# A change to a kernel

A Trainium2 kernel in raw Bass. Each change is traced through the code before it is run; then its result is given, and at the end why.

## The inputs

From the reference program:

~~~python
D_MODEL = 1024
BATCH = 1
SEQ = 1024
DEPTH = 1
DEC_BATCH = 1
DEC_SEQ = 64
PAST_LEN = 1024
CHUNK = 64
NORM_EPS = 1e-6
LOG_FLOOR = 1e-30
HG_HEADS = 4
HG_DK = 128
HG_DV = 128
HG_KW = HG_HEADS * HG_DK
HG_W = HG_HEADS * HG_DV
GLA_HEADS = 4
GLA_DK = 64
GLA_DV = 128
GLA_KW = GLA_HEADS * GLA_DK
GLA_W = GLA_HEADS * GLA_DV
GLA_GATE_RANK = 16
GLA_GATE_NORM = 16.0
IN_SPLITS = (HG_KW, HG_KW, HG_W, HG_W, GLA_KW, GLA_KW, GLA_W, GLA_W, GLA_GATE_RANK, D_MODEL, D_MODEL)
IN_COLS = sum(IN_SPLITS)
N_GROUPS = 4
EXPERTS_PER_GROUP = 8
N_EXPERTS = N_GROUPS * EXPERTS_PER_GROUP
TOPK_IN_GROUP = 2
D_EXPERT = 512
MOE_BLOCK = 128
kernel_name = 'hybrid_hgrn2_gla_hmoe_stream_step'
_drawn_inputs = setup_inputs
def setup_inputs(seed: int = 0) -> dict:
    key = jax.random.key(seed)
    ks = jax.random.split(key, 32)
    f32 = jnp.float32
    def nrm(k, shape, scale):
        return jax.random.normal(k, shape, f32) * scale
    D = D_MODEL
    return {
        'x_prompt': nrm(ks[0], (BATCH, SEQ, D), 1.0),
        'x_sample': nrm(ks[1], (DEC_BATCH, DEC_SEQ, D), 1.0),
        'c_prompt': nrm(ks[2], (BATCH, D), 1.0),
        'c_sample': nrm(ks[3], (DEC_BATCH, D), 1.0),
        'state_hgrn': nrm(ks[4], (DEPTH, DEC_BATCH, HG_HEADS, HG_DK, HG_DV), 0.5),
        'state_gla': nrm(ks[5], (DEPTH, DEC_BATCH, GLA_HEADS, GLA_DK, GLA_DV), 2.0),
        'w_ada': nrm(ks[6], (DEPTH, D, 6 * D), 0.5 * D ** -0.5),
        'b_ada': nrm(ks[7], (DEPTH, 6 * D), 0.02),
        'norm_mix': 1.0 + nrm(ks[8], (DEPTH, D), 0.02),
        'norm_ffn': 1.0 + nrm(ks[9], (DEPTH, D), 0.02),
        'w_in': nrm(ks[10], (DEPTH, D, IN_COLS), D ** -0.5),
        'hg_lb': nrm(ks[11], (DEPTH, HG_KW), 0.5),
        'hg_onorm': 1.0 + nrm(ks[12], (DEPTH, HG_DV), 0.02),
        'w_gk2': nrm(ks[13], (DEPTH, GLA_GATE_RANK, GLA_KW), GLA_GATE_RANK ** -0.5),
        'b_gk': nrm(ks[14], (DEPTH, GLA_KW), 0.1),
        'gla_onorm': 1.0 + nrm(ks[15], (DEPTH, GLA_DV), 0.02),
        'w_br_a': nrm(ks[16], (DEPTH, HG_W, D), HG_W ** -0.5),
        'w_br_b': nrm(ks[17], (DEPTH, GLA_W, D), GLA_W ** -0.5),
        'w_out': nrm(ks[18], (DEPTH, D, D), D ** -0.5),
        'w_rg': nrm(ks[19], (DEPTH, D, N_GROUPS), D ** -0.5),
        'b_rg': nrm(ks[20], (DEPTH, N_GROUPS), 0.01),
        'w_re': nrm(ks[21], (DEPTH, D, N_EXPERTS), D ** -0.5),
        'b_re': nrm(ks[22], (DEPTH, N_EXPERTS), 0.01),
        'w_e_gate': nrm(ks[23], (DEPTH, N_EXPERTS, D, D_EXPERT), D ** -0.5),
        'w_e_up': nrm(ks[24], (DEPTH, N_EXPERTS, D, D_EXPERT), D ** -0.5),
        'w_e_down': nrm(ks[25], (DEPTH, N_EXPERTS, D_EXPERT, D), D_EXPERT ** -0.5),
        'norm_final': 1.0 + nrm(ks[26], (D,), 0.02),
    }
def setup_inputs(seed=0):
    import zlib
    import numpy as np
    out = dict(_drawn_inputs(seed))
    spreads = {}
    factors = {'state_hgrn': 8.0,
     'norm_ffn': 5.388,
     'hg_onorm': 8.0,
     'gla_onorm': 8.0,
     'b_rg': 8.0,
     'b_re': 8.0,
     'norm_final': 2.776}
    for name, (base, spread) in spreads.items():
        noise = np.random.default_rng([zlib.crc32(name.encode()), seed]).standard_normal(out[name].shape)
        drawn = base * np.exp(spread * noise) if base else spread * noise
        out[name] = __import__('jax').numpy.asarray(drawn.astype(out[name].dtype))
    for name, factor in factors.items():
        out[name] = (out[name] * factor).astype(out[name].dtype)
    return out
~~~

## The kernel

This version passes the check below. Parts that the changes do not touch are left out, as marked.

~~~python
from contextlib import ExitStack
from dataclasses import dataclass
from typing import Callable
import numpy as np
import concourse.bass as bass
from concourse import mybir
F32 = mybir.dt.float32
F32R = mybir.dt.float32r
BF16 = mybir.dt.bfloat16
I32 = mybir.dt.int32
U32 = mybir.dt.uint32
ALU = mybir.AluOpType
ACT = mybir.ActivationFunctionType
AX = mybir.AxisListType
P = 128
D = 1024
KD = D // P
T_PROMPT = 1024
T_SAMPLE = 64
T = T_PROMPT + T_SAMPLE
# ... lines 21 to 32 left out
NL = len(HALVES)
START = 20
MERGED_AT = 229344 - 8 * KD * T
# ... lines 36 to 46 left out
class Stage:
# ... lines 48 to 51 left out
        return self
    def __exit__(self, *a):
        return self.ctx.__exit__(*a)
# ... lines 55 to 60 stand in the diff
        return self.ctx.enter_context(self.nc.psum_tensor(f"{self.name}_psum_{name}", shape, dtype))
    def sem(self, name):
        s = self.nc.alloc_semaphore(f"{self.name}_{name}")
        self.sems.append(s)
        return s
# ... lines 66 to 69 left out
    def block(self):
        self.held = self.sem("held")
        self.ctx.callback(self.clear)
        return self.ctx.enter_context(self.nc.Block())
    def clear(self):
# ... lines 75 to 79 left out
def split_matmul(nc, out, lhs, rhs, start, stop):
    nc.tensor.matmul(out, lhs[0], rhs[0], start=start, stop=False)
    nc.tensor.matmul(out, lhs[0], rhs[1], start=False, stop=False)
    return nc.tensor.matmul(out, lhs[1], rhs[0], start=False, stop=stop)
# ... lines 84 to 101 left out
def condition(nc, a, s, h, h_hi, h_lo, ident, eps, spaces):
# ... lines 103 to 119 left out
    c_cols, stat, scale, shift = spaces["c_cols"], spaces["stat"], spaces["scale"], spaces["shift"]
# ... lines 121 to 135 left out
    h_full, hi_done, lo_done = s.sem("h_full"), s.sem("hi_done"), s.sem("lo_done")
# ... lines 137 to 146 left out
    def loads(sp):
# ... lines 148 to 165 left out
    def set_up(pool):
        nc.gpsimd.memset(ident[:], 0.0).then_inc(zeroed, 1)
        nc.gpsimd.memset(eps[:, :], EPS).then_inc(eps_ready, 1)
        nc.gpsimd.memset(stat[:, :, :], 1.0).then_inc(rows_zero, 1)
# ... lines 170 to 173 left out
    def round_channels(pool, i):
# ... lines 175 to 180 left out
        nc.gpsimd.tensor_copy(h_hi[:, k, c0:c0 + n], hf[i % NHF][:, 0:n]).then_inc(hi_done, 1)
    def square(act, t):
# ... lines 183 to 188 left out
        nc.scalar.activation(junk[t % 2][0:n, :], x[t][0:n, :], ACT.Square, scale=float(D) ** -0.5,
                             accum_out=stat[0:n, 0, t:t + 1]).then_inc(sumsq, 1)
    def root(act, i):
        ta, tb = GROUPS[i]
        act.wait_ge(sumsq, tb)
        nc.scalar.activation(stat[:, 1, ta:tb], stat[:, 0, ta:tb], ACT.Ln, bias=eps[:, :]).then_inc(rstd_act, 1)
        act.wait_ge(rstd_act, 2 * i + 1)
        nc.scalar.activation(stat[:, 2, ta:tb], stat[:, 1, ta:tb], ACT.Exp, scale=-0.5).then_inc(rstd_act, 1)
    def keep_turned_act(act, t):
        t0, n = TILES[t]
        act.wait_ge(x_turned, t + 1)
        nc.scalar.activation(xT[:, 0:KD // 2, t0:t0 + n], p_x[t % 2][:, 0:KD // 2, 0:n], ACT.Copy).then_inc(turned_act, 1)
# ... lines 201 to 233 left out
    def affine(act, part, blocks=(0, HK)):
        half, c = divmod(part, len(COLS))
        act.wait_ge(affine_ready, half + 1)
        act.wait_ge(turned_dve if half else turned_act, TILES_OF[c])
        for i in range(part * HK + blocks[0], part * HK + blocks[1]):
            k = PIECES[i][0]
            if i >= NHF:
                act.wait_ge(lo_done, i - NHF + 1)
# ... lines 242 to 246 left out
        V = nc.vector
# ... lines 248 to 250 left out
        V.scalar_tensor_tensor(out=q[3], in0=q[0], scalar=EPS, in1=q[2], op0=ALU.add, op1=ALU.mult).then_inc(rstd_dve, 1)
        dve.wait_ge(rstd_dve, 3 * i + 1)
        V.scalar_tensor_tensor(out=q[4], in0=q[3], scalar=-0.5, in1=q[2], op0=ALU.mult, op1=ALU.mult).then_inc(rstd_dve, 1)
        dve.wait_ge(rstd_dve, 3 * i + 2)
        V.scalar_tensor_tensor(out=q[5], in0=q[4], scalar=1.5, in1=q[2], op0=ALU.add, op1=ALU.mult).then_inc(rstd_dve, 1)
# ... lines 256 to 281 left out
    def prepare(dve):
        V = nc.vector
        dve.wait_ge(c_act, 3)
        V.scalar_tensor_tensor(out=c_tmp[:, :], in0=small[0:2 * KD, :], scalar=0.0, in1=c_tmp[:, :],
                               op0=ALU.min, op1=ALU.subtract).then_inc(c_dve, 1)
# ... lines 287 to 327 left out
    def low_channels(dve, i):
# ... lines 329 to 331 left out
        nc.vector.tensor_tensor(h_lo[:, k, c0:c0 + n], hf[i % NHF][:, 0:n], h_hi[:, k, c0:c0 + n].bitcast(F32),
                                ALU.subtract).then_inc(lo_done, 1)
# ... lines 334 to 370 left out
    return Conditioning(loads=loads, more_loads=more_loads, last_rows=last_rows, full_rows=full_rows, set_up=set_up, round_channels=round_channels, normalise=normalise,
                        prepare=prepare, keep_ada=keep_ada, set_affine=set_affine, low_channels=low_channels,
                        turn_rows=turn_rows, turn=turn, ada=ada, turn_mod=turn_mod, sems=[turned_act, turned_dve, lo_done, sumsq])
def mixers(nc, a, h, h_hi, h_lo, m_hi, m_lo, merged, ident, mod_d, mix_d, gate_d, outs, consts, ahead):
    UNITS = [("gla", 0), ("gla", 1), ("hg", 0), ("hg", 1), ("hg", 2), ("hg", 3)]
    NU, NC = len(UNITS), len(COLS)
# ... lines 377 to 393 left out
    def first(u):
# ... lines 395 to 414 left out
    loads = [b for b, c in order if c == 0 and b[1] != "logit"]
# ... lines 416 to 421 left out
    with Stage(nc, "x") as s:
        ones, mean, filled_in = s.sb("ones", [P, P]), s.sb("mean", [P, P]), s.sem("filled_in")
        w = s.sb("w", [P, 2, KD, P])
        w_hi, w_lo = s.sb("w_hi", [P, 2, KD, P], F32R), s.sb("w_lo", [P, 2, KD, P], F32R)
# ... lines 426 to 430 left out
        diag, sc = s.sb("diag", [P, 2, NL, 64]), s.sb("sc", [P, 2, P])
# ... lines 432 to 435 left out
        assert nc.sbuf_base <= MERGED_AT
# ... lines 437 to 441 left out
        late_mod = s.sb("late_mod", [P, KD, P])
        spaces = {"c_cols": s.sb("c_cols", [P, KD, 2]), "scale": s.sb("scale", [P, KD, 2]), "shift": s.sb("shift", [P, KD, 2]),
# ... lines 444 to 451 stand in the diff
        w_hi_done, w_lo_done = s.sem("w_hi_done"), s.sem("w_lo_done")
        proj_done, proj_kept = s.sem("proj_done"), s.sem("proj_kept")
# ... lines 454 to 469 left out
        a_done, b_done_m, a_gated, b_gated, piece_done = (
            s.sem("a_done"), s.sem("b_done_m"), s.sem("a_gated"), s.sem("b_gated"), s.sem("piece_done"))
        m_hi_done, m_lo_done = s.sem("m_hi_done"), s.sem("m_lo_done")
# ... lines 473 to 483 left out
        LATE_FIRST, LATE_CHUNKS = 2 * D // 512, {3: (0, 3), 4: (3, 6), 5: (6, 8)}
# ... lines 485 to 491 left out
        w_out = a["w_out"].rearrange("l (k p) c -> p (l k) c", p=P)
        NB, LAST, MIX_ROWS = KD // 2, HG_HEADS - 1, [4, 5, 6, 7, 0, 1, 2]
# ... lines 494 to 500 left out
        def _(sp):
            cond.loads(sp)
            col = column(*loads[0])
            sp.dma_start(w[:, 0], w_cols[:, :, col:col + P]).then_inc(w_in[0], 16)
# ... lines 505 to 510 left out
            for n, (u, name) in list(enumerate(loads))[1:]:
# ... lines 512 to 514 left out
                sp.dma_start(w[:, n % 2], w_cols[:, :, col:col + P]).then_inc(w_in[n % 2], 16)
# ... lines 516 to 529 left out
            def branch_weights(i):
                n = len(loads) + i
                sp.wait_ge(w_lo_done, n - 1)
                for half in range(2):
                    sp.dma_start(w[:, n % 2, half * NB:(half + 1) * NB], w_branch[half][:, :, i * P:(i + 1) * P]).then_inc(w_in[n % 2], 16)
# ... lines 535 to 548 left out
            for n, row in enumerate(MIX_ROWS):
# ... lines 550 to 556 left out
            for i in range(3, KD):
# ... lines 558 to 560 left out
                if i == 3:
                    sp.wait_ge(o_kept, J0[NU])
                    sp.wait_ge(state_ready, NU * (NT + 1))
# ... lines 564 to 569 stand in the diff
            cond.set_up(pool)
            nc.gpsimd.memset(ones[:, :], 1.0).then_inc(filled_in, 1)
            nc.gpsimd.memset(mean[:, :], 1.0 / P).then_inc(filled_in, 1)
            for n in range(len(loads)):
                reach(pool, w_in[n % 2], 16 * (n // 2 + 1))
                if n >= 2:
                    reach(pool, proj_done, place[loads[n - 2], NC - 1] + 1)
                nc.gpsimd.tensor_copy(w_hi[:, n % 2], w[:, n % 2]).then_inc(w_hi_done, 1)
                if n == 0:
                    for i in range(2 * NC * NB):
                        cond.round_channels(pool, i)
                        if i == 2 * NB - 1:
# ... lines 582 to 584 left out
                            nc.gpsimd.tensor_tensor(lr_both[:, :, RANK:2 * RANK], lr_w[:, :, :], lr_both[:, :, 0:RANK].bitcast(F32),
                                                    ALU.subtract).then_inc(lr_split, 1)
            def branch_high(i):
                n = len(loads) + i
                pool.wait_ge(w_in[n % 2], 16 * (len(loads) // 2 + 2 * (i // 2 + 1)))
                if i < 2:
                    pool.wait_ge(proj_done, place[loads[n - 2], NC - 1] + 1)
                else:
                    pool.wait_ge(a_done, (i - 1) * NC)
                nc.gpsimd.tensor_copy(w_hi[:, n % 2], w[:, n % 2]).then_inc(w_hi_done, 1)
# ... lines 595 to 602 left out
        def _(pe):
            def project(u, name, c):
                c0, n = COLS[c]
                e = place[(u, name), c]
                reach(pe, proj_kept, e - 1)
                if name == "logit":
                    i = UNITS[u][1]
                    nc.tensor.matmul(p_proj[:, e % 2, 0:n], gk2[:, i * P:(i + 1) * P], lr[:, c0:c0 + n],
                                     start=True, stop=True).then_inc(proj_done, 1)
                    return
                i = load_no[u, name]
                if c == 0:
                    reach(pe, w_lo_done, i + 1)
                for k_ in range(KD):
                    m = split_matmul(nc, p_proj[:, e % 2, 0:n], (w_hi[:, i % 2, k_, :], w_lo[:, i % 2, k_, :]),
                                     (h_hi[:, k_, c0:c0 + n], h_lo[:, k_, c0:c0 + n]), k_ == 0, k_ == KD - 1)
                m.then_inc(proj_done, 1)
            def late_ada(u, name, c):
                for p in late_at.get((u, name, c), ()):
                    j, q_ = divmod(p, 4)
                    at = (1 + j - LATE_CHUNKS[u][0]) * P
# ... lines 624 to 654 left out
            def outputs(u, j):
# ... lines 656 to 671 left out
                nc.tensor.matmul(po, vt[:, :], sc[:, j % 2, 0:n], start=False, stop=True).then_inc(o_done, 1)
# ... lines 673 to 692 left out
            def branch_b(i, c):
                pe.wait_ge(w_lo_done, len(loads) + i + 1)
                if i:
                    pe.wait_ge(b_gated, (i - 1) * NC + c + 1)
# ... lines 697 to 705 left out
            def branch_a(i, c, rows):
                if i:
                    pe.wait_ge(a_gated, (i - 1) * NC + c + 1)
# ... lines 709 to 719 left out
            def first_block(half, c):
                c0, n = COLS[c]
                out = p_proj[:, c, 0:n] if c < 2 else p_sc[:, 0, 0:n]
                for i in range(NB):
                    k_ = half * NB + i
# ... lines 725 to 739 left out
            pe.wait_ge(w_lo_done, 1)
# ... lines 741 to 764 left out
            for u in range(NU):
# ... lines 766 to 783 left out
                for j in range(NS[u]):
# ... lines 785 to 788 left out
                    for (of, name), c in filled(u, j):
                        project(of, name, c)
# ... lines 791 to 801 left out
                branch_a(0, c, [LAST])
            for i in range(1, KD):
                for c in range(NC):
# ... lines 805 to 810 stand in the diff
            def keep(u, name, c):
                c0, n = COLS[c]
                e = place[(u, name), c]
# ... lines 814 to 821 left out
                bank = p_sc[:, 0] if (u, name, c) == (0, "k", 2) else p_proj[:, e % 2]
# ... lines 823 to 825 left out
                if name == "logit":
                    i = UNITS[u][1]
                    nc.scalar.activation(dst[:, c0:c0 + n], bank[:, 0:n], ACT.Identity, bias=b_gk[:, i:i + 1]).then_inc(proj_kept, 1)
                elif name == "q" and not HG[u]:
                    nc.scalar.activation(dst[:, c0:c0 + n], bank[:, 0:n], ACT.Copy, scale=float(GLA_DK) ** -0.5).then_inc(proj_kept, 1)
                else:
                    nc.scalar.activation(dst[:, c0:c0 + n], bank[:, 0:n], ACT.Copy).then_inc(proj_kept, 1)
# ... lines 833 to 903 left out
            def keep_output(u, j):
# ... lines 905 to 907 left out
                nc.scalar.activation(v[sub][:, t0:t0 + n], p_o[:, j % 2, 0:n], ACT.Copy).then_inc(o_kept, 1)
            def keep_tok(u, i):
# ... lines 910 to 912 left out
                nc.scalar.activation(tok[0:n, i % 2, 0:1 + SUB[u], :], p_tok[0:n, 0:(1 + SUB[u]) * P].rearrange("p (a c) -> p a c", c=P),
                                     ACT.Copy).then_inc(tok_kept, 1)
# ... lines 915 to 939 left out
            for c, (c0, n) in enumerate(COLS):
                reach(act, lr_done, c + 1)
                low = p_sc[0:2 * RANK, 1, 0:n] if c == 0 else p_o[0:2 * RANK, c - 1, 0:n]
                nc.scalar.activation(lr[:, c0:c0 + n], low, ACT.Copy).then_inc(lr_kept, 1)
# ... lines 944 to 950 left out
            for u in range(NU):
# ... lines 952 to 1049 left out
                for j in range(NS[u]):
# ... lines 1051 to 1064 left out
                    if not HG[u]:
                        if 0 <= j - filled_by(u, "x2") < 3:
                            gate_x_part(u, 2, j - filled_by(u, "x2"))
                        if j == filled_by(u, "x2") + 4:
# ... lines 1069 to 1072 left out
            for c, (c0, n) in enumerate(COLS):
# ... lines 1074 to 1077 left out
            for c, (c0, n) in enumerate(COLS):
                act.wait_ge(last_ready, c + 1)
                nc.scalar.activation(h_hi[:, LAST, c0:c0 + n], v[0][:, c0:c0 + n], ACT.Copy).then_inc(last_hi, 1)
            gate_x_out(u, NX[u] - 1)
            states_out(u)
            for i in range(KD):
                for c, (c0, n) in enumerate(COLS):
                    if i + 1 == KD:
                        act.wait_ge(piece_done, i * NC + c + 1)
                        nc.scalar.activation(m_hi[:, i, c0:c0 + n], merged[:, i, c0:c0 + n], ACT.Copy).then_inc(m_hi_done, 1)
# ... lines 1088 to 1093 stand in the diff
            V = nc.vector
            def decay_log(u):
                reach(dve, z_act, 3 * u + 3)
                V.scalar_tensor_tensor(out=t1[:, :], in0=(k[u % 2] if HG[u] else b)[:, :], scalar=0.0, in1=t1[:, :],
                                       op0=ALU.min, op1=ALU.subtract).then_inc(z_dve, 1)
            def decay_bound(u):
                kk = k[u % 2]
                reach(dve, z_dve, 3 * u + 1)
                if HG[u]:
                    V.tensor_tensor(kk[:, :], t1[:, :], kk[:, :], ALU.subtract).then_inc(z_dve, 1)
# ... lines 1104 to 1113 left out
            def level_diff(u, l):
# ... lines 1115 to 1118 left out
                V.tensor_tensor(ll[:, :, 0, :], r, bb[:, :, 0, :], ALU.subtract).then_inc(lev_diff, 1)
                V.tensor_tensor(ll[:, :, 1, :], bb[:, :, 1, :], r, ALU.subtract).then_inc(lev_diff, 1)
            def ends_diff(u):
                for c0, n, m in ((0, P, NT), (T_PROMPT, T_SAMPLE, 1)):
                    bb = b[:, c0:c0 + n * m].rearrange("p (m n) -> p m n", n=n)
                    V.tensor_tensor(ke[:, c0:c0 + n * m].rearrange("p (m n) -> p m n", n=n),
                                    bb[:, :, n - 1:n].broadcast_to([P, m, n]), bb, ALU.subtract).then_inc(ke_diff, 1)
            def query_low(u):
                reach(dve, q_act, 4 * N_HG[u] + 3)
                V.scalar_tensor_tensor(out=qe[:, :], in0=q[:, :], scalar=0.0, in1=qe[:, :],
                                       op0=ALU.min, op1=ALU.subtract).then_inc(q_dve, 1)
# ... lines 1130 to 1148 left out
            def gate_x(u, n_):
                xi = G0[u] + n_
                reach(dve, x_act, 4 * xi + 3)
                V.scalar_tensor_tensor(out=x[xi % 2][:, :], in0=x[xi % 2][:, :], scalar=0.0, in1=tg[:, :],
                                       op0=ALU.min, op1=ALU.subtract).then_inc(x_dve, 1)
            def gate_g(u, sub):
                reach(dve, g_act, 4 * (H0[u] + sub) + 3)
                V.scalar_tensor_tensor(out=tg[:, :], in0=g[sub][:, :], scalar=0.0, in1=tg[:, :],
                                       op0=ALU.min, op1=ALU.subtract).then_inc(g_dve, 1)
# ... lines 1158 to 1168 left out
            def mask(u, j):
# ... lines 1170 to 1176 left out
                if n == P:
                    V.tensor_copy(sc[0:64, j % 2, 64:P], p_sc[0:64, j % 2, NL * 64:NL * 64 + 64]).then_inc(cross_ready, 1)
# ... lines 1179 to 1194 left out
            def next_low():
# ... lines 1196 to 1200 left out
                V.tensor_tensor(w_lo[:, n % 2], w[:, n % 2], w_hi[:, n % 2].bitcast(F32), ALU.subtract).then_inc(w_lo_done, 1)
                low_no += 1
            def mix_low(n):
                row = MIX_ROWS[n]
                dve.wait_ge(mix_hi_done, n + 1)
                V.tensor_tensor(h_lo[:, row, :], land[:, row, :], h_hi[:, row, :].bitcast(F32), ALU.subtract).then_inc(mix_lo_done, 1)
# ... lines 1207 to 1217 left out
            def last_low(c):
                c0, n = COLS[c]
                dve.wait_ge(last_hi, c + 1)
                V.tensor_tensor(h_lo[:, LAST, c0:c0 + n], v[0][:, c0:c0 + n], h_hi[:, LAST, c0:c0 + n].bitcast(F32),
                                ALU.subtract).then_inc(last_lo, 1)
            def gate_b(i, c):
                c0, n = COLS[c]
                dve.wait_ge(b_done_m, i * NC + c + 1)
                V.tensor_tensor(merged[:, i, c0:c0 + n], gates[i][1][:, c0:c0 + n], bank_b[c][:, 0:n], ALU.mult).then_inc(b_gated, 1)
            def gate_a(i, c):
# ... lines 1228 to 1230 left out
                V.tensor_tensor(part, gates[i][0][:, c0:c0 + n], bank_a[c][:, 0:n], ALU.mult).then_inc(a_gated, 1)
                dve.wait_ge(a_gated, i * NC + c + 1)
                V.tensor_tensor(merged[:, i, c0:c0 + n], merged[:, i, c0:c0 + n], part, ALU.add).then_inc(piece_done, 1)
            def merged_low(i, c0, n):
                dve.wait_ge(m_hi_done, i + 1 if n == T else i + 1 + [x for x, _ in COLS].index(c0))
                V.tensor_tensor(m_lo[:, i, c0:c0 + n], merged[:, i, c0:c0 + n], m_hi[:, i, c0:c0 + n].bitcast(F32),
                                ALU.subtract).then_inc(m_lo_done, 1)
            def keep_late(u):
# ... lines 1239 to 1241 left out
                for j in range(ja, jb):
                    at = (1 + j - ja) * P
# ... lines 1244 to 1254 left out
            V.memset(sc[:, :, :], 0.0).then_inc(sc_zero, 1)
# ... lines 1256 to 1259 left out
            for u in range(NU):
# ... lines 1261 to 1319 left out
                for j in range(NS[u]):
# ... lines 1321 to 1330 left out
                    if u + 1 < NU:
                        if j == filled_by(u, first(u + 1)[0]) + 3:
                            decay_log(u + 1)
                        if j == filled_by(u, first(u + 1)[0]) + 4:
                            decay_bound(u + 1)
                    if not HG[u] and j == filled_by(u, "x2") + 3:
# ... lines 1337 to 1350 left out
            for i in range(KD):
                dve.wait_ge(gate_in[i % 2], 32 * (i // 2 + 1))
                for c in range(NC):
# ... lines 1354 to 1359 stand in the diff
                        next_low()
                    if i + 1 == KD and c:
                        merged_low(i, *COLS[c - 1])
# ... lines 1363 to 1369 left out
    reach(eng, done, n0 + 3)
def out_router(nc, a, mod_d, x2_d, h2_d, m_hi, m_lo, ident, consts, route, early, ahead):
    NTT = NT + 1
# ... lines 1373 to 1394 stand in the diff
        h2_scaled, h2_ready, h2_turned, hT_ready, logits_done = (
            s.sem("h2_scaled"), s.sem("h2_ready"), s.sem("h2_turned"), s.sem("hT_ready"), s.sem("logits_done"))
        routed, gap_ready, gap_exp, diff_ready, ratio_ready = (
# ... lines 1398 to 1400 left out
        w_out = a["w_out"].rearrange("l (k p) c -> p (l k) c", p=P)
# ... lines 1402 to 1409 left out
        gmax, gsum, group, best, first, second, ratio, den, g8 = (scratch(NTT, 1) for _ in range(9))
# ... lines 1411 to 1419 left out
        def _(sp):
            sp.dma_start(h2[:, 0, 0:P], a["shapes"][:, NMASK + P + 4 * (NT + 1):]).then_inc(tri_in, 16)
            ROW_ORDER, PARTS = [(g, i) for g in range(2) for i in range(3)], (2, 4, 3)
            def mod_rows(g, i):
# ... lines 1424 to 1430 stand in the diff
                mod_rows(g, i)
            sp.dma_start(x2[:, 0, :], a["norm_ffn"].partition_broadcast(P)).then_inc(rows_in, 16)
            sp.dma_start(w_r[:, :, 0:4], a["w_rg"].rearrange("l (k p) c -> p (l k) c", p=P)).then_inc(small_in, 16)
            sp.dma_start(w_r[:, :, 4:36], a["w_re"].rearrange("l (k p) c -> p (l k) c", p=P)).then_inc(small_in, 16)
            sp.dma_start(b_r[:, 0:4], a["b_rg"].partition_broadcast(P)).then_inc(small_in, 16)
            sp.dma_start(b_r[:, 4:36], a["b_re"].partition_broadcast(P)).then_inc(small_in, 16)
            def store(t):
                t0, n = TILES[t]
                reach(sp, x2_ready, t + 1)
                sp.dma_start(x2_d[t0:t0 + n, :], x2[0:n, t % 2, :]).then_inc(x2_out[t % 2], 16)
                reach(sp, h2_ready, t + 1)
                sp.dma_start(h2_d[t0:t0 + n, :], h2[0:n, t % 2, :]).then_inc(h2_out[t % 2], 16)
# ... lines 1443 to 1449 left out
            def weights(i):
                part, e, half = weight_order()[i]
                sp.dma_start(weight_rows(early["w"][i], part), weight_view(a, part, e, half)).then_inc(early["w_in"][i], 16)
            reach(sp, m_done, NTT)
# ... lines 1454 to 1462 left out
        def _(pool):
            nc.gpsimd.memset(m_before[:, :], 0.0).then_inc(ready, 1)
            nc.gpsimd.memset(ones_b[:, :], 1.0).then_inc(ready, 1)
            pool.wait_ge(tri_in, 16)
            nc.gpsimd.tensor_copy(tri_b[:, :], h2[:, 0, 0:P]).then_inc(ready, 1)
            nc.gpsimd.memset(m_all[:, :], 0.0).then_inc(ready, 1)
            nc.gpsimd.memset(eid[:, :, :], 0.0).then_inc(ready, 1)
# ... lines 1470 to 1478 stand in the diff
                reach(act, x2_ready, t + 1)
                if t == 0:
# ... lines 1481 to 1485 left out
                nc.scalar.activation(h2[0:n, t % 2, :], x2[0:n, t % 2, :], ACT.Square, scale=float(D) ** -0.5,
# ... lines 1487 to 1491 left out
            def keep_turned(t):
# ... lines 1493 to 1496 left out
                nc.scalar.activation(hT[:, :, 0:n], p_h[:, :, 0:n], ACT.Copy).then_inc(hT_ready, 1)
# ... lines 1498 to 1510 left out
        def _(dve):
# ... lines 1512 to 1518 left out
            def residual(t):
# ... lines 1520 to 1523 left out
                V.tensor_tensor(x2[0:n, t % 2, :], p_m[0:n, t % 2, :], rows[0:n, g, 0, :], ALU.mult).then_inc(m_gated, 1)
                reach(dve, m_gated, t + 1)
                reach(dve, x_in[t % 2], 16 * (t // 2 + 1))
                V.tensor_tensor(x2[0:n, t % 2, :], x2[0:n, t % 2, :], x[0:n, t % 2, :], ALU.add).then_inc(x2_ready, 1)
            def norm(t):
# ... lines 1529 to 1535 left out
                V.tensor_tensor(h2[0:n, t % 2, :], h2[0:n, t % 2, :], rows[0:n, g, 2, :], ALU.add).then_inc(h2_ready, 1)
            def keep_logits(t):
                n = TILES[t][1]
                reach(dve, logits_done, t + 1)
                V.tensor_tensor(lg[0:n, t, :], p_l[0:n, 0:36], b_r[0:n, :], ALU.add).then_inc(logits_kept, 1)
            def choose(b):
# ... lines 1542 to 1578 left out
                V.tensor_tensor(of(m_tile), of(hot)[:, :, 0, :], of(hot)[:, :, 1, :], ALU.add).then_inc(hot_ready, 1)
# ... lines 1580 to 1593 left out
            def count_tiles(out, tb):
                step(V.tensor_reduce(counted, m_tile[:, 0:tb, :].rearrange("p t e -> p e t"), AX.X, ALU.add))
                step(V.tensor_copy(out, counted))
            def place(t):
# ... lines 1598 to 1600 left out
                for k in range(2):
                    V.tensor_scalar(at[0:n, t % 2, k, :], consts["slots"][0:n, :], pos[0:n, t, k:k + 1], None, ALU.is_equal)
                V.tensor_tensor(digits[0:n, t % 2], hot[0:n, t].unsqueeze(2).broadcast_to([n, 2, 2, NE]),
                                consts["digits"][0:n, t].unsqueeze(3).broadcast_to([n, 2, 2, NE]), ALU.mult).then_inc(at_ready, 1)
            def add_table(b):
                placed = p_r[:, 384:384 + 2 * NE].rearrange("p (a e) -> p a e", e=NE)
                reach(dve, table_done, BATCHES[b][1])
                if b:
# ... lines 1609 to 1617 stand in the diff
                                       op0=ALU.add, op1=ALU.mult).then_inc(rows_scaled, 1)
            dve.wait_ge(rows_scaled, 2)
            dve.wait_ge(small_in, 64)
# ... lines 1621 to 1637 left out
            count_tiles(m_before[:, :], first_end)
# ... lines 1639 to 1642 left out
            step(V.memset(m_tile[TILES[NT][1]:P, NT, :], 0.0))
# ... lines 1644 to 1651 left out
        def _(pe):
            def project(t, half):
                t0, n = TILES[t]
                c = 512 * half
                if t >= 2 and half == 0:
# ... lines 1657 to 1663 stand in the diff
                n = TILES[t][1]
                reach(pe, h2_ready, t + 1)
                if t:
                    reach(pe, hT_ready, t)
                for k in range(KD):
                    m = nc.tensor.transpose(p_h[:, k, 0:n], h2[0:n, t % 2, k * P:(k + 1) * P], ident[0:n, 0:n])
                m.then_inc(h2_turned, 1)
            def logits(t):
# ... lines 1672 to 1677 left out
                for k in range(KD):
                    m = nc.tensor.matmul(p_l[0:n, 0:36], hT[:, k, 0:n], w_r[:, k, :], start=(k == 0), stop=(k == KD - 1))
                m.then_inc(logits_done, 1)
            def rank(b):
# ... lines 1682 to 1687 left out
                for t in range(ta, tb):
                    n = TILES[t][1]
                    out = p_r[:, t * NE:(t + 1) * NE]
                    m = nc.tensor.matmul(out, tri_b[0:n, :], m_tile[0:n, t, :], start=True, stop=(t == 0))
                    if ta:
                        m = nc.tensor.matmul(out, ones_b[:, :], m_before[:, :], start=False, stop=(t == ta))
                    for i in range(ta, t):
                        m = nc.tensor.matmul(out, ones_b[:, :], m_tile[:, i, :], start=False, stop=(i == t - 1))
                m.then_inc(rank_done, 1)
            def table(t, b):
                n = TILES[t][1]
                ta, tb = BATCHES[b]
                reach(pe, at_ready, t + 1)
                for k in range(2):
# ... lines 1702 to 1715 stand in the diff
                        table(i, 0)
                turn(t)
# ... lines 1718 to 1720 left out
                if t + 2 < NTT:
                    project(t + 2, 0)
                logits(t)
                if t + 2 < NTT:
                    project(t + 2, 1)
# ... lines 1726 to 1730 left out
NE = 32
F = 512
# ... lines 1733 to 1750 left out
def experts(nc, a, mod_d, x2_d, outs, consts, route, table_d, h2_d, y_d, ident, early):
    N, KF, HALF = CAP, F // P, 512
    order = weight_order()
    place = {m: i for i, m in enumerate(order)}
    with Stage(nc, "e") as s:
        w, w_in = early["w"], early["w_in"]
# ... lines 1757 to 1765 left out
        p_g, p_u, p_h = s.psum("g", [P, F]), s.psum("u", [P, F]), s.psum("h", [P, KF, N])
        p_c = s.psum("c", [P, 512])
        NTT = NT + 1
        NK = 2 * NTT
# ... lines 1770 to 1775 left out
        first, base, slot, over = (s.sb(x, [P, NK]) for x in ("first", "base", "slot", "over"))
        dest = s.sb("dest", [P, NK], I32)
        before, owner = s.sb("before", [1, NOVER, NE]), s.sb("owner", [1, NOVER])
# ... lines 1779 to 1784 left out
        hi_done, lo_done = ({m: s.sem(f"{m}_{x}_done") for m in "gud"} for x in ("hi", "lo"))
# ... lines 1786 to 1818 left out
        stat = s.sb("stat", [P, 6, NTT])
# ... lines 1820 to 1835 left out
        def _(sp):
            for i, (part, e, half) in enumerate(order):
# ... lines 1838 to 1841 left out
                sp.dma_start(staged(part, e, half), weight_view(a, part, e, half)).then_inc(w_in[i % RING], 16)
            for part, t in (("g", 0), ("u", NT // 2)):
                sp.wait_ge(lo_done[part], 2 * NE)
                sp.dma_start(early["x2_rows"][:, t:t + NT // 2, :],
                             x2_d[t * P:(t + NT // 2) * P, :].rearrange("(t p) d -> p t d", p=P)).then_inc(x2_in, 16)
            sp.wait_ge(lo_done["d"], 2 * NE - 2)
            sp.dma_start(x3[NT][0:T_SAMPLE], x2_d[T_PROMPT:T, :]).then_inc(x2_in, 16)
            for g in range(2):
                sp.dma_start(g2[:, g, :], mod_d[g:g + 1, 5 * D:6 * D].partition_broadcast(P)).then_inc(rows_in, 16)
# ... lines 1851 to 2045 left out
        def _(dve):
# ... lines 2047 to 2119 left out
            with dve.If(n > 0):
                dve.wait_ge(v_tbl_in, landed(1))
                V.tensor_scalar(v_src[:, :], v_tbl[:, :], 1, None, ALU.logical_shift_right).then_inc(v_src_ready, 1)
                with dve.Fori(0, n) as e:
                    dve.wait_ge(v_silu_act, after(e * 4 + 3))
                    V.scalar_tensor_tensor(out=v_act[:, :], in0=p_g[:, :], scalar=0.0, in1=v_act[:, :],
                                           op0=ALU.min, op1=ALU.subtract).then_inc(v_silu_dve, 1)
# ... lines 2127 to 2168 left out
        def _(pe):
            def turn_x(e):
# ... lines 2171 to 2173 left out
                cols = xg[:, e % 2, :].rearrange("n (p k) -> n k p", k=KD)
# ... lines 2175 to 2188 left out
            def turn_hidden(e):
# ... lines 2190 to 2192 left out
                cols = hid[:, :].rearrange("n (p f) -> n f p", f=KF)
# ... lines 2194 to 2262 left out
def shape_constants():
# ... lines 2264 to 2270 left out
    digits = np.stack([left // 64, left % 64], axis=-1).reshape(P, -1)
    return np.concatenate([x.astype(np.float32) for x in levels + [count, digits, tri]], axis=1)
NMASK = NL * 64
def program(nc, a, outs, scratch):
    with Stage(nc, "all") as s:
# ... lines 2276 to 2279 left out
        consts = {"eps": eps, "shapes": shapes[:, :], "onorm_hg": onorm[:, 0:1], "onorm_gla": onorm[:, 1:2],
                  "masks": shapes[:, 0:NMASK].rearrange("p (l t) -> p l t", t=64),
                  "count": shapes[:, NMASK:NMASK + NE], "slots": shapes[:, NMASK:NMASK + P],
                  "digits": shapes[:, NMASK + P:].rearrange("p (t k a) -> p t k a", k=2, a=2)}
        NTT = NT + 1
# ... lines 2285 to 2287 left out
        m_hi = nc.alloc_sbuf_tensor_at("mg_hi", [P, KD, T], F32R, offset=MERGED_AT)
        m_lo = nc.alloc_sbuf_tensor_at("mg_lo", [P, KD, T], F32R, offset=MERGED_AT + 4 * KD * T)
        merged = nc.alloc_sbuf_tensor_at("mg_sum", [P, KD, T], F32, offset=MERGED_AT + 4 * KD * T)
# ... lines 2291 to 2297 stand in the diff
            rows = {kind: tuple(x.rearrange("l b h k v -> (l b h k) v") for x in o)
                    for kind, o in (("hg", (outs[2], outs[4])), ("gla", (outs[3], outs[5])))}
            mixers(nc, a, h, h_hi, h_lo, m_hi, m_lo, merged, ident, scratch["mod"], scratch["mix"], scratch["gate"], rows, consts,
                   ahead)
        with Stage(nc, "mg") as m:
            m.starts.update(hi=MERGED_AT, lo=MERGED_AT + 4 * KD * T)
            m.sb("fence", [P, 2 * KD * T], side="right")
            early = {"stage": m, "w_in": [m.sem(f"w_in{i}") for i in range(RING)],
                     "w": [ring[:, i, :] for ring in [m.over(f"ring_{x}", x, 0, [P, RING // 2, 2048]) for x in ("hi", "lo")]
                           for i in range(RING // 2)]}
            with wo:
                wo.sb("fence", [P, 4 * D], side="right")
                out_router(nc, a, scratch["mod"], scratch["x2"], scratch["h2"], m_hi, m_lo, ident, consts, route, early, ahead)
                wo.clear()
            x2_rows = m.over("x2", "hi", 0, [P, NT, D])
            rest = m.over("rows", "lo", 0, [P, 4, D])
            early.update(x2=[x2_rows[:, t, :] for t in range(NT)] + [rest[:, 0, :]], x2_rows=x2_rows, g2=rest[:, 1:3, :], nf=rest[:, 3, :])
            experts(nc, a, scratch["mod"], scratch["x2"], outs, consts, route, scratch["table"], scratch["h2"], scratch["y"], ident, early)
            m.clear()
OUTPUTS = [(1, T_PROMPT, D), (1, T_SAMPLE, D), (1, 1, HG_HEADS, HG_DK, DV), (1, 1, GLA_HEADS, GLA_DK, DV),
# ... lines 2318 to 2320 left out
def kernel(**inputs):
# ... lines 2322 to 2330 left out
    scratch = {n: nc.dram_tensor(f"scratch_{n}", shape, dtype).ap() for n, (shape, dtype) in SCRATCH.items()}
# ... lines 2332 to 2334 left out
~~~

## The check

Each version is built for the chip and then run in the instruction-level simulator with its race detector on. The run must end, and the outputs must be finite and agree with the reference within bounds. A version can fail by a data race, a semaphore race, a deadlock, NaN or inf, wrong values, a read of memory that it has not written, or a refusal by the build. The simulator fills memory that was never written with NaN and refuses most reads of bytes that still belong to an earlier tile.

## Change 1, to the kernel above

~~~diff
--- before.py
+++ after.py
@@ -55,6 +55,10 @@
     def sb(self, name, shape, dtype=F32, side="left"):
         self.starts[name] = -(-self.nc.sbuf_base // 32) * 32
         return self.ctx.enter_context(self.nc.sbuf_tensor(f"{self.name}_{name}", shape, dtype, side=side))
+    def keep_clear(self, start, size):
+        at = -(-self.nc.sbuf_base // 32) * 32
+        assert at <= start
+        self.sb(f"clear{start}", [P, (start + size - at) // 4])
     def over(self, name, other, start, shape, dtype=F32):
         return self.nc.alloc_sbuf_tensor_at(f"{self.name}_{name}", shape, dtype, offset=self.starts[other] + start)
     def psum(self, name, shape, dtype=F32):
@@ -444,8 +448,10 @@
                   "stat": s.sb("stat", [P, 6, NT + 1]), "norm_cols": s.sb("norm_cols", [P, KD])}
         late = [s.over(f"late_{name}", name, 0, [P, 2, 512]) for name in ("v1", "g1", "lr")]
         land = h.over("land", "lo", 0, [P, KD, T])
+        ahead["first"] = [s.over("out0", "x0", 0, [P, 2, D], F32R), s.over("out1", "w", 0, [P, 2, D], F32R)]
+        ahead["first_at"] = [s.starts["x0"], s.starts["w"]]
         gates = [(v[1], g[1])] + [(t1, tg) if i % 2 else (x[0], x[1]) for i in range(1, KD)]
-        p_proj, p_sc = s.psum("proj", [P, 2, 512]), s.psum("sc", [P, 2, 512])
+        p_proj, p_sc = ahead["p_m"][:, 0:2, :], ahead["p_m"][:, 2:4, :]
         p_tok, p_o, p_u = s.psum("tok", [P, 512]), s.psum("o", [P, 2, 512]), s.psum("u", [P, 512])
         lr_in, lr_split, lr_done, lr_kept = s.sem("lr_in"), s.sem("lr_split"), s.sem("lr_done"), s.sem("lr_kept")
         w_in = [s.sem(f"w_in{i}") for i in range(2)]
@@ -564,6 +570,9 @@
                     sp.wait_ge(state_out, 16 * (2 * NU))
                 if i >= 4:
                     sp.dma_start(ahead["w"][:, i - 4, :], w_out[:, i - 4, :]).then_inc(ahead["w_in"][i - 4], 16)
+            for k_ in range(2):
+                sp.wait_ge(ahead["lo_done"], k_ + 1)
+                sp.dma_start(ahead["w"][:, k_, :], w_out[:, 4 + k_, :]).then_inc(ahead["w_in"][k_], 16)
             sp.wait_ge(late_out, 64)
         @block.gpsimd
         def _(pool):
@@ -805,6 +814,14 @@
                     branch_b(i, c)
                 for c in range(NC):
                     branch_a(i, c, range(NB))
+            pe.wait_ge(m_lo_done, 1)
+            pe.wait_ge(ahead["lo_done"], 1)
+            for t, (bank, gated) in enumerate(((p_proj, b_gated), (p_sc, a_gated))):
+                pe.wait_ge(gated, (KD - 1) * NC + 2)
+                for half in range(2):
+                    cols = slice(512 * half, 512 * half + 512)
+                    split_matmul(nc, bank[:, half, :], (m_hi[:, 0, t * P:(t + 1) * P], m_lo[:, 0, t * P:(t + 1) * P]),
+                                 (ahead["first"][0][:, 0, cols], ahead["first"][0][:, 1, cols]), True, False)
         @block.scalar
         def _(act):
             nc.scalar.preload_act_table_set("natural_log_exp_and_others")
@@ -1088,6 +1105,11 @@
                 if i + 1 < KD:
                     act.wait_ge(piece_done, (i + 1) * NC)
                     nc.scalar.activation(m_hi[:, i, :], merged[:, i, :], ACT.Copy).then_inc(m_hi_done, 1)
+                if i + 2 == KD:
+                    act.wait_ge(w_lo_done, len(loads) + KD)
+                    for k_ in range(2):
+                        act.wait_ge(ahead["w_in"][k_], 16)
+                        nc.scalar.activation(ahead["first"][k_][:, 0, :], ahead["w"][:, k_, :], ACT.Copy).then_inc(ahead["hi_done"], 1)
             reach(act, state_out, 16 * (2 * NU))
         @block.vector
         def _(dve):
@@ -1354,6 +1376,11 @@
                     gate_b(i, c)
                 if i:
                     merged_low(i - 1, 0, T)
+                if i + 1 == KD:
+                    for k_ in range(2):
+                        dve.wait_ge(ahead["hi_done"], k_ + 1)
+                        V.tensor_tensor(ahead["first"][k_][:, 1, :], ahead["w"][:, k_, :], ahead["first"][k_][:, 0, :].bitcast(F32),
+                                        ALU.subtract).then_inc(ahead["lo_done"], 1)
                 for c in range(NC):
                     gate_a(i, c)
                     if c == 0:
@@ -1373,22 +1400,24 @@
     eid, pos, wts, m_all = route["eid"], route["pos"], route["wts"], route["m_all"]
     with Stage(nc, "o") as s:
         w = ahead["w"]
-        w_hi, w_lo = s.sb("w_hi", [P, KD, D], F32R), s.sb("w_lo", [P, KD, D], F32R)
+        w_hi_rest, w_lo_rest = s.sb("w_hi", [P, KD - 2, D], F32R), s.sb("w_lo", [P, KD - 2, D], F32R)
+        w_hi = [x[:, 0, :] for x in ahead["first"]] + [w_hi_rest[:, k, :] for k in range(KD - 2)]
+        w_lo = [x[:, 1, :] for x in ahead["first"]] + [w_lo_rest[:, k, :] for k in range(KD - 2)]
+        x2, x, hT, at = s.sb("x2", [P, 2, D]), s.sb("x", [P, 2, D]), s.sb("hT", [P, KD, P]), s.sb("at", [P, 2, 2, P], BF16)
+        s.keep_clear(ahead["first_at"][1], 8 * D)
         rows = s.sb("rows", [P, 2, 3, D])
-        x, x2, h2 = s.sb("x", [P, 2, D]), s.sb("x2", [P, 2, D]), s.sb("h2", [P, 2, D])
-        hT = s.sb("hT", [P, KD, P])
-        stat = s.sb("stat", [P, 2, 8])
-        w_r, b_r = s.sb("w_r", [P, KD, 36]), s.sb("b_r", [P, 36])
-        m_tile, m_before = s.sb("m_tile", [P, NTT, NE], BF16), s.sb("m_before", [P, NE], BF16)
+        m_before, stat, b_r = s.sb("m_before", [P, NE], BF16), s.sb("stat", [P, 2, 8]), s.sb("b_r", [P, 36])
+        s.keep_clear(ahead["first_at"][0], 8 * D)
+        digits, h2 = s.sb("digits", [P, 2, 2, 2, NE], BF16), s.sb("h2", [P, 2, D])
+        w_r, m_tile = s.sb("w_r", [P, KD, 36]), s.sb("m_tile", [P, NTT, NE], BF16)
         tri_b, ones_b = s.sb("tri_b", [P, P], BF16), s.sb("ones_b", [P, P], BF16)
-        p_m, p_h = s.psum("m", [P, 2, D]), s.psum("h", [P, KD, P])
-        at, digits = s.sb("at", [P, 2, 2, P], BF16), s.sb("digits", [P, 2, 2, 2, NE], BF16)
+        p_m, p_h = ahead["p_m"][:, :, :].rearrange("p (t h) n -> p t (h n)", t=2), s.psum("h", [P, KD, P])
         BATCHES = [(0, 6), (6, NTT)]
         p_l, p_r = s.psum("l", [P, 512]), s.psum("r", [P, 512])
         at_ready, table_done, tri_in = s.sem("at_ready"), s.sem("table_done"), s.sem("tri_in")
         w_in = ahead["w_in"]
         x_in, x2_out, h2_out = ([s.sem(f"{name}{i}") for i in range(2)] for name in ("x_in", "x2_out", "h2_out"))
-        w_hi_done, w_lo_done = s.sem("w_hi_done"), s.sem("w_lo_done")
+        w_hi_done, w_lo_done = ahead["hi_done"], ahead["lo_done"]
         rows_in, rows_scaled, small_in, ready = s.sem("rows_in"), s.sem("rows_scaled"), s.sem("small_in"), s.sem("ready")
         m_done, m_gated, x2_ready, sumsq, rstd_act, rstd_dve = (
             s.sem("m_done"), s.sem("m_gated"), s.sem("x2_ready"), s.sem("sumsq"), s.sem("rstd_act"), s.sem("rstd_dve"))
@@ -1424,7 +1453,7 @@
                 sp.dma_start(rows[:, g, i, :], mod_d[g:g + 1, PARTS[i] * D:(PARTS[i] + 1) * D].partition_broadcast(P)).then_inc(rows_in, 16)
             for g, i in ROW_ORDER[:2]:
                 mod_rows(g, i)
-            for k in range(4, KD):
+            for k in range(6, KD):
                 reach(sp, w_lo_done, k - 3)
                 sp.dma_start(w[:, k % 4, :], w_out[:, k, :]).then_inc(w_in[k % 4], 16)
             for g, i in ROW_ORDER[2:]:
@@ -1470,9 +1499,9 @@
             nc.gpsimd.memset(pos[:, :, :], 0.0).then_inc(ready, 1)
         @block.scalar
         def _(act):
-            for k in range(KD):
+            for k in range(2, KD):
                 reach(act, w_in[k % 4], 16 * (k // 4 + 1))
-                nc.scalar.activation(w_hi[:, k, :], w[:, k % 4, :], ACT.Copy).then_inc(w_hi_done, 1)
+                nc.scalar.activation(w_hi[k], w[:, k % 4, :], ACT.Copy).then_inc(w_hi_done, 1)
             def statistic(t):
                 n = TILES[t][1]
                 q = stat[0:n, t % 2]
@@ -1609,9 +1638,9 @@
                     step(V.tensor_tensor(tsum[:, :, :], tsum[:, :, :], placed, ALU.add))
                 else:
                     step(V.tensor_copy(tsum[:, :, :], placed))
-            for k in range(KD):
+            for k in range(2, KD):
                 reach(dve, w_hi_done, k + 1)
-                V.tensor_tensor(w_lo[:, k, :], w[:, k % 4, :], w_hi[:, k, :].bitcast(F32), ALU.subtract).then_inc(w_lo_done, 1)
+                V.tensor_tensor(w_lo[k], w[:, k % 4, :], w_hi[k].bitcast(F32), ALU.subtract).then_inc(w_lo_done, 1)
             dve.wait_ge(rows_in, 112)
             for g in range(2):
                 V.scalar_tensor_tensor(out=rows[:, g, 1, :], in0=rows[:, g, 1, :], scalar=1.0, in1=x2[:, 0, :],
@@ -1657,7 +1686,7 @@
                     reach(pe, m_gated, t - 1)
                 for k in range(KD):
                     m = split_matmul(nc, p_m[0:n, t % 2, c:c + 512], (m_hi[:, k, t0:t0 + n], m_lo[:, k, t0:t0 + n]),
-                                     (w_hi[:, k, c:c + 512], w_lo[:, k, c:c + 512]), k == 0, k == KD - 1)
+                                     (w_hi[k][:, c:c + 512], w_lo[k][:, c:c + 512]), k == 0, k == KD - 1)
                 if half:
                     m.then_inc(m_done, 1)
             def turn(t):
@@ -1702,14 +1731,14 @@
                     m = nc.tensor.matmul(p_r[:, 384:384 + 2 * NE], at[0:n, t % 2, k, :], digits[0:n, t % 2, k].rearrange("p a e -> p (a e)"),
                                          start=(t == ta and k == 0), stop=(t == tb - 1 and k == 1))
                 m.then_inc(table_done, 1)
-            for k in range(KD):
+            for k in range(1, KD):
                 reach(pe, w_lo_done, k + 1)
-                for c in (0, 512):
-                    m = split_matmul(nc, p_m[:, 0, c:c + 512], (m_hi[:, k, 0:P], m_lo[:, k, 0:P]),
-                                     (w_hi[:, k, c:c + 512], w_lo[:, k, c:c + 512]), k == 0, k == KD - 1)
-            m.then_inc(m_done, 1)
-            for half in range(2):
-                project(1, half)
+                for t in range(2):
+                    for c in (0, 512):
+                        m = split_matmul(nc, p_m[:, t, c:c + 512], (m_hi[:, k, t * P:(t + 1) * P], m_lo[:, k, t * P:(t + 1) * P]),
+                                         (w_hi[k][:, c:c + 512], w_lo[k][:, c:c + 512]), False, k == KD - 1)
+                    if k == KD - 1:
+                        m.then_inc(m_done, 1)
             for t in range(NTT):
                 if t == NT:
                     for i in range(BATCHES[0][1] // 2):
@@ -2291,7 +2320,8 @@
         assert nc.sbuf_top == MERGED_AT + 8 * KD * T
         wo = Stage(nc, "wo")
         ahead = {"w": nc.alloc_sbuf_tensor_at("wo_ring", [P, 4, D], F32, offset=MERGED_AT - 16 * D),
-                 "w_in": [wo.sem(f"w_in{i}") for i in range(4)]}
+                 "w_in": [wo.sem(f"w_in{i}") for i in range(4)], "hi_done": wo.sem("hi_done"), "lo_done": wo.sem("lo_done")}
+        ahead["p_m"] = wo.psum("m", [P, 4, 512])
         with Stage(nc, "h") as h:
             h_hi = h.sb("hi", [P, KD, T], F32R)
             h_lo = h.sb("lo", [P, KD, T], F32R)
~~~

### Trace

1. The hunks, in order.
- `keep_clear`: a padding tile that moves the SBUF allocator past a byte range.
- mixers: `ahead["first"]` = `out0` over `x0` and `out1` over `w`, each `[P, 2, D]` F32R (8192 bytes per partition). `p_proj` and `p_sc` become banks 0:2 and 2:4 of `ahead["p_m"]`.
- SP: `w_out` rows 4 and 5 go into ring slots 0 and 1 after `lo_done`.
- PE tail: the k = 0 matmuls of tiles 0 and 1, with `start=True, stop=False`.
- ACT at i = 6: high parts into `first[k_][:, 0]`, incrementing `hi_done`.
- DVE at i = 7: low parts into `first[k_][:, 1]`, incrementing `lo_done`.
- out_router: `w_hi` and `w_lo` become lists, SBUF is reordered with two `keep_clear` calls, `p_m` comes from `ahead`, and the semaphores come from `ahead`.
- out_router loops: SP from k = 6, ACT and DVE from k = 2, PE from k = 1 over both tiles.
- program: two semaphores and PSUM `[P, 4, 512]` in `wo`.

2. PSUM space. mixers holds 4 (`p_m`) + 1 + 2 + 1 = 8 banks, and out_router holds 4 + 2 + 1 + 1 = 8. experts holds 4 more in its printed lines (`p_g`, `p_u`, `p_h`, `p_c`). Both sums fit, and `wo` is opened and exited by `with wo:` before experts.

3. Semaphore counts. `hi_done` and `lo_done` reach 2 in mixers. For k = 2..7 ACT takes `hi_done` to 3..8, and DVE waits `k + 1` each time, which matches. `w_in[0]` stands at 16 from the load at i = 4 and reaches 32 with row 4. ACT at k = 4 waits `16 * (4 // 4 + 1)` = 32. SP at k = 6 waits `w_lo_done >= 3`, the low part of k = 2, before it refills slot 2; k = 7 waits for 4. `m_done` is incremented twice at k = 7, as before.

Can the wait `w_in[k_] >= 16` be met by the second load? That load waits on `lo_done >= k_+1`, which follows `hi_done`, which follows this wait. The answer is no.

4. Deadlock. ACT at i = 6 waits `w_lo_done >= len(loads) + 8`. `branch_b(7)` waits for the same value, so it is reachable. DVE at i = 7 waits on `hi_done`, so the last `next_low` must come earlier in DVE order. It sits under `if c == 0:` after `gate_a`. Its further condition is in left-out lines. PE cannot run `branch_b(7)` without that low part, and `gate_b(7)` precedes the new wait, so the low part is issued earlier. The ring loads at i = 4, 5 need nothing from i = 7. The printed lines show no cycle.

5. Who last uses `w` before `out1` is written? `w` is `[P, 2, KD, P]`, 2·8·128·4 = 8192 bytes, exactly `out1`. The readers are the Pool copy into `w_hi` and `V.tensor_tensor(w_lo..., w..., w_hi...)`. ACT's wait on the final `w_lo_done` follows the last low part, which reads `w_hi` and so follows the Pool copy. The DMAs into `w` precede both readers. DVE's write of `out1[:, 1]` follows `hi_done`. This closes.

6. Who last uses the bytes under `out0`? `out0` is 8192 bytes from `starts["x0"]`. `merged[:, i, c0:c0+n]` takes `gates[i][...][:, c0:c0+n]` with columns up to T, so `x[0]` spans at least 1088·4 = 4352 bytes. `out0` therefore covers `x0` and up to 3840 bytes of the next tile, whose declaration is left out. `gates[6]` = `(x[0], x[1])`, and `gates[7]` = `(t1, tg)`.
- ACT writes `out0[:, 0]` (bytes 0..4095) after `act.wait_ge(piece_done, 7 * NC)`. Each `piece_done` follows `a_gated`, which the read of `gates[6][0]` increments. This closes.
- DVE writes `out0[:, 1]` (bytes 4096..8191) after `hi_done`, hence after `piece_done >= 21`. If the next tile is `x[1]`, its reader `gate_b(6, c)` writes `merged`, which `gate_a`'s add consumes before `piece_done`. No gate load for i = 8 exists.
- The printed lines show no later reader of these bytes.

7. PSUM in the PE tail. Does DVE still read a bank that the tail writes? With NC = 3 (`c < 2 else p_sc` in `first_block`), the waits are `b_gated >= 23` before `p_proj` and `a_gated >= 23` before `p_sc`. Those values cover c = 0 and 1 of i = 7. That fits `bank_b[0:2]` = `p_proj` and `bank_a[0:2]` = `p_sc`, with c = 2 in other banks. The definitions of `bank_a` and `bank_b` are left out. `m_lo_done >= 1` covers `m_hi[:, 0]` and `m_lo[:, 0]`, from `merged_low(0, 0, T)`. `lo_done >= 1` covers `first[0]`.

8. Accumulation across the stage boundary. The banks are t = 0 → 0, 1 and t = 1 → 2, 3. The rearrange `(t h) n -> t (h n)` maps `p_m[:, t, c:c+512]` to bank 2t + c/512, which agrees. Each bank gets one `start=True` at k = 0 over all 512 columns and 128 partitions. The Trainium skill page "PSUM — Partial Sum Buffer" states that only TensorE changes the written-bits and that a matmul without `first_mm` adds where the bit is set. The tail is PE's last work in mixers, and the k = 1 loop comes first in out_router. No other `start=True` reaches those banks in between, so the sums are right.

9. SBUF layout in out_router, counted from its base B.
- Before the first `keep_clear`: 24576·2 + 8192·2 + 4096 + 1024 = 70656 bytes.
- In mixers, `h_hi` and `h_lo` take 34816·2 = 69632, and `ones` and `mean` add 1024. So `w` starts at B + 70656, provided `h` holds nothing more and both stages begin at B.
- `assert at <= start` then holds with equality. The pad is 8192 bytes and ends at B + 78848.
- `rows` adds 24576, giving 103424. `m_before` 64, `stat` 64 and `b_r` 144 give 103696, rounded up to 103712.
- In mixers, `w_hi` and `w_lo` end at 78848 + 16384 = 95232. `x0` must start at or after 103712. The tiles in between are left out; two `[P, T]` tiles would reach 103936.
- Growth is 8192·2 of pads plus a gap, less 16384 from the smaller `w_hi` and `w_lo`. It is small, and the full total cannot be formed.

10. Reads of `first` in out_router. PE reads `w_hi[0]`, `w_lo[0]`, `w_hi[1]` and `w_lo[1]` under the names `x_out0` and `x_out1`, the names ACT and DVE wrote them under. The pad tiles are never written. `project(t >= 2)` reads all k after `w_lo_done >= 8`. No out_router tile overlaps these ranges once the asserts hold. `h2[:, 0, 0:P]` and `x2[:, 0, :]` are written by DMA before their readers.

11. Operand legality. ACT Copy into F32R and DVE subtract into F32R have the same form as the existing `w_hi` and `w_lo` lines. All inputs start at partition 0. The moving operand is 512 columns, one bank. GpSimd touches no new PSUM.

12. Neighbours and removed blocks.
- The removed `project(1, half)` carried no wait, because its wait is under `t >= 2`.
- The DVE subtract reads `first[k_][:, 0]` after `hi_done`. Its neighbours `merged_low` and `gate_a` touch other bytes.
- SP's refill of a ring slot waits on `lo_done`, which follows both readers of that slot.
- The ring at `MERGED_AT - 16*D` was loaded at i >= 4 before. The two new loads use the same bytes.

13. Weighing. No fault appears in the printed lines. The remaining risks are in left-out lines: the second `keep_clear` assert, the bank map, and the tile after `x0`. The riskiest new access is the tail matmul into `p_proj` and `p_sc`, closed by `pe.wait_ge(gated, (KD - 1) * NC + 2)`. The forecast is a pass.

Verdict before the run: it passes the check (chance of passing: 77 in 100).

### Result

The version passed the check.

## Why change 1 passed

A near version read memory that it had not written, or went out of bounds:

~~~text
RuntimeError: Attempt to read data for psum tensor o_psum_m (id: 6) accessed memory that's potentially conflicting with
  - x_psum_proj (line 65, 
~~~

From that version to this one:

~~~diff
--- before.py
+++ after.py
@@ -452,5 +452,5 @@
         ahead["first_at"] = [s.starts["x0"], s.starts["w"]]
         gates = [(v[1], g[1])] + [(t1, tg) if i % 2 else (x[0], x[1]) for i in range(1, KD)]
-        p_proj, p_sc = s.psum("proj", [P, 2, 512]), s.psum("sc", [P, 2, 512])
+        p_proj, p_sc = ahead["p_m"][:, 0:2, :], ahead["p_m"][:, 2:4, :]
         p_tok, p_o, p_u = s.psum("tok", [P, 512]), s.psum("o", [P, 2, 512]), s.psum("u", [P, 512])
         lr_in, lr_split, lr_done, lr_kept = s.sem("lr_in"), s.sem("lr_split"), s.sem("lr_done"), s.sem("lr_kept")
@@ -1412,5 +1412,5 @@
         w_r, m_tile = s.sb("w_r", [P, KD, 36]), s.sb("m_tile", [P, NTT, NE], BF16)
         tri_b, ones_b = s.sb("tri_b", [P, P], BF16), s.sb("ones_b", [P, P], BF16)
-        p_m, p_h = s.psum("m", [P, 2, D]), s.psum("h", [P, KD, P])
+        p_m, p_h = ahead["p_m"][:, :, :].rearrange("p (t h) n -> p t (h n)", t=2), s.psum("h", [P, KD, P])
         BATCHES = [(0, 6), (6, NTT)]
         p_l, p_r = s.psum("l", [P, 512]), s.psum("r", [P, 512])
@@ -2322,4 +2322,5 @@
         ahead = {"w": nc.alloc_sbuf_tensor_at("wo_ring", [P, 4, D], F32, offset=MERGED_AT - 16 * D),
                  "w_in": [wo.sem(f"w_in{i}") for i in range(4)], "hi_done": wo.sem("hi_done"), "lo_done": wo.sem("lo_done")}
+        ahead["p_m"] = wo.psum("m", [P, 4, 512])
         with Stage(nc, "h") as h:
             h_hi = h.sb("hi", [P, KD, T], F32R)
~~~

The weakest point is the accumulation group that spans two stages. The mixers tail writes k = 0 with `True, False` into `p_proj` and `p_sc`. out_router then adds k = 1..7 with `False, k == KD - 1` into `p_m`, so those sums depend on bytes written before its stage began.

It holds because `ahead["p_m"] = wo.psum("m", [P, 4, 512])` is allocated once, outside both stages. `p_proj`, `p_sc` and `p_m` are views of it. `p (t h) n -> p t (h n)` puts tile t, column c in the tensor's bank 2t + c/512, where the tail wrote.

In the near version each stage allocated its own tensor. The k = 0 sums of tile 0 lay in `x_psum_proj` (those of tile 1 in `x_psum_sc`) and the access came through `o_psum_m`; the printed part of the message pairs `o_psum_m` with `x_psum_proj`. The instruction is not named. It is likely the first `start=False` matmul at k = 1.

The deciding rule comes from the message: in the simulator, most reads of bytes must be made under the tensor that wrote them. The Trainium skill page "PSUM — Partial Sum Buffer" differs. It states that the written-bits belong to physical PSUM and are shared by tensors aliasing a bank. On a chip the near version could sum correctly if the banks coincided (not run). The unchanged kernel was safe with separate tensors because `k == 0` restarted every group inside out_router.

The trace in hindsight. Step 8 decided it by mapping `p_m` onto the banks that the tail wrote. It argued from written-bits and did not state that the single tensor is what the simulator requires. Step 13 ranked the wait for 23 above that risk.

Left-out lines or guesses carried step 2 ("experts holds 4 more", with `CAP` unprinted), step 4 (the body of `next_low`, lines 1196 to 1200; its call is printed directly under `if c == 0:`, so no further condition stands at the call), step 6 (the tile after `x0`), step 7 (`bank_a`, `bank_b`) and step 9 (the common base, the start of `x0`). The result settles that both `keep_clear` asserts hold and that the simulator found no race on those banks or on `out0`.

To carry over. When a change starts a PSUM accumulation in one stage and continues it with `start=False` in the next, check that both stages use views of one tensor allocated outside them. Check also that the views map each tile and column range to the same bank.
